# A change to a kernel

A Trainium2 kernel in Tile. Each change is traced through the code before it is run; then its result is given, and at the end why.

## The inputs

From the reference program:

~~~python
D_MODEL = 1024
BATCH = 1
SEQ = 1024
DEPTH = 2
CTX_LEN = 256
GRID_W = 64
N_EVEN = (DEPTH + 1) // 2
N_ODD = DEPTH // 2
NORM_EPS = 1e-6
F32 = jnp.float32
LRU_WIDTH = D_MODEL
LRU_HEADS = 8
LRU_HEAD_DIM = LRU_WIDTH // LRU_HEADS
LRU_CONV = 4
LRU_C = 8.0
S5_WIDTH = D_MODEL // 2
S5_GROUP = 16
S5_GROUPS = S5_WIDTH // S5_GROUP
S5_STATE = 64
S5_DT_MIN = 1e-3
S5_DT_MAX = 1e-1
EVEN_SPLITS = (LRU_WIDTH, 2 * LRU_WIDTH, 2 * LRU_WIDTH + S5_WIDTH)
EVEN_IN = 2 * LRU_WIDTH + 2 * S5_WIDTH
EVEN_MIX = LRU_WIDTH + S5_WIDTH
MLA_HEADS = 8
MLA_Q_RANK = 384
MLA_KV_RANK = 256
MLA_NOPE = 128
MLA_ROPE = 64
MLA_V = 128
MLA_WIDTH = MLA_HEADS * MLA_V
MLA_SPLITS = (MLA_Q_RANK, MLA_Q_RANK + MLA_KV_RANK, MLA_Q_RANK + MLA_KV_RANK + MLA_ROPE)
MLA_IN = MLA_Q_RANK + MLA_KV_RANK + MLA_ROPE + MLA_WIDTH
MLA_SCALE = 1.0 / math.sqrt(MLA_NOPE + MLA_ROPE)
ROPE_AXIS = MLA_ROPE // 2
ROPE_BASE = 10000.0
Q_BLOCK = 128
kernel_name = 'hybrid_rglru_s5_mla_prefix_dit'
~~~

The reference program's inputs, by name, type and shape:

~~~text
x: float32 [1, 1024, 1024]
c: float32 [1, 1024]
ctx: float32 [1, 256, 1024]
c_ctx: float32 [1024]
norm_g: float32 [2, 1024]
mod_w: float32 [2, 1024, 3072]
mod_b: float32 [2, 3072]
ev_w_in: float32 [1, 1024, 3072]
lru_conv_w: float32 [1, 4, 1024]
lru_conv_b: float32 [1, 1024]
lru_wr: float32 [1, 2, 8, 128, 128]
lru_br: float32 [1, 2, 1024]
lru_wi: float32 [1, 2, 8, 128, 128]
lru_bi: float32 [1, 2, 1024]
lru_lam: float32 [1, 2, 1024]
s5_lam_re: float32 [1, 2, 32, 64]
s5_lam_im: float32 [1, 2, 32, 64]
s5_log_dt: float32 [1, 2, 32, 64]
s5_b_re: float32 [1, 2, 32, 64, 16]
s5_b_im: float32 [1, 2, 32, 64, 16]
s5_c_re: float32 [1, 2, 32, 16, 64]
s5_c_im: float32 [1, 2, 32, 16, 64]
s5_d: float32 [1, 32, 16]
s5_glu_w: float32 [1, 512, 512]
s5_glu_b: float32 [1, 512]
ev_w_out: float32 [1, 1536, 1024]
mla_w_in: float32 [1, 1024, 1728]
mla_q_norm: float32 [1, 384]
mla_w_uq: float32 [1, 384, 1536]
mla_kv_norm: float32 [1, 256]
mla_w_ukv: float32 [1, 256, 2048]
mla_w_out: float32 [1, 1024, 1024]
final_g: float32 [1024]
~~~

## The kernel

This version passes the check below. Parts that the changes do not touch are left out, as marked.

~~~python
import math
from contextlib import ExitStack
import numpy as np
import concourse.bass as bass
import concourse.tile as tile
from concourse import mybir
F32 = mybir.dt.float32
F32R = mybir.dt.float32r
AF = mybir.ActivationFunctionType
ALU = mybir.AluOpType
PSUM = bass.MemoryType.PSUM
DRAM = bass.MemoryType.DRAM
NCTX, NLAT, NT = 256, 1024, 1280
BLK = ((0, 256), (256, 512), (768, 512))
SEG = ((0, 256, 1), (256, 1024, 0))
CH, NCH = 8, 160
EXT = NCH + 32
MAGIC = 1.5 * 2.0 ** 23
TWO_PI = float(np.float32(6.283185))
ONE_PI = TWO_PI / 2
INV_2PI = 1.0 / (2.0 * math.pi)
C1 = 6.28125
C2 = float(np.float32(np.round((2 * math.pi - C1) * 2 ** 21) / 2 ** 21))
C3 = 2 * math.pi - C1 - C2
EPS = 1e-6
SCALE = 1.0 / math.sqrt(192.0)
def shape_constants():
# ... lines 28 to 36 left out
    c = np.arange(NCH)[None, :]
    tau = np.where(d == 0, c, np.where(c < 32, 31 - c, 191 - c)).astype(np.float32)
    dmask = np.zeros((4, 2, 16, 16), np.float32)
    dmask[:, 0] = np.eye(16)
    inv = np.float32(10000.0) ** (-np.arange(0, 32, 2, dtype=np.float32) / np.float32(32))
    t = np.arange(NLAT)
    row = (t // 64).astype(np.float32)[:, None] * inv
    col = (t % 64).astype(np.float32)[:, None] * inv
    cosr, sinr = [], []
    for a in (row, col):
        cosr += [np.cos(a).T, np.cos(a).T]
        sinr += [-np.sin(a).T, np.sin(a).T]
    cosr, sinr = np.concatenate(cosr, 0), np.concatenate(sinr, 0)
    rope = np.stack([np.concatenate([cosr, cosr], 0), np.concatenate([sinr, sinr], 0)], 1)
    return {
# ... lines 52 to 57 stand in the diff
            lru_wi, lru_bi, lru_lam, s5_lam_re, s5_lam_im, s5_log_dt, s5_b_re, s5_b_im, s5_c_re, s5_c_im,
            s5_d, s5_glu_w, s5_glu_b, ev_w_out, mla_w_in, mla_q_norm, mla_w_uq, mla_kv_norm, mla_w_ukv,
            mla_w_out, final_g):
    def chan(a):
        return a.reshape(*a.shape[:-1], -1, 128)
    def wtiles(w, n=128):
        k, m = w.shape
        return w.reshape(k // 128, 128, m // n, n).transpose(2, 1, 0, 3)
    def states(a):
        return a[0].transpose(0, 2, 1).reshape(128, 32)
    out = {}
    out["xT"] = np.concatenate([ctx[0], x[0]], 0).T.reshape(8, 128, NT)
# ... lines 70 to 76 left out
    out["w_in"] = wtiles(ev_w_in[0])
    out["lru"] = np.concatenate([
# ... lines 79 to 82 left out
    out["gate_w"] = np.stack([lru_wr[0], lru_wi[0]], 1).reshape(4, 8, 128, 128).transpose(1, 2, 0, 3)
# ... lines 84 to 104 left out
class Kernel:
    def __init__(self, ctx, tc, t):
        self.tc, self.nc, self.t = tc, tc.nc, t
        self.const = ctx.enter_context(tc.tile_pool(name="const", bufs=1))
        self.dram = ctx.enter_context(tc.tile_pool(name="dram", bufs=1, space=DRAM))
        self.n = 0
        self.last = self.extra = None
        self.vk = "g", 3
    def pool(self, name, side="left"):
        return self.tc.alloc_tile_pool(name=name, bufs=1, side=side, reuse_waits="tile")
    def tl(self, pool, shape, tag, bufs, dtype=F32):
        self.n += 1
        return pool.tile(shape, dtype, name=f"{tag}_{self.n}", tag=tag, bufs=bufs)
    def big(self, shape=(128, NT), dtype=F32, name="b"):
        self.n += 1
        return self.slots.tile(list(shape), dtype, name=f"{name}_{self.n}", tag="big", bufs=11)
    def far(self, shape=(128, NT), dtype=F32, name="f"):
        self.n += 1
        return self.rslots.tile(list(shape), dtype, name=f"{name}_{self.n}", tag="far", bufs=16)
    def more(self, shape=(128, NT), dtype=F32, name="m"):
        if self.extra is None:
            return self.big(shape, dtype, name)
        self.n += 1
        return self.extra.tile(list(shape), dtype, name=f"{name}_{self.n}", tag="more", bufs=7)
    def bslot(self, shape=(128, NT), dtype=F32, name="s"):
        self.n += 1
        return self.bp.tile(list(shape), dtype, name=f"{name}_{self.n}", tag="b", bufs=8)
    def bank(self, shape, tag, bufs):
        n = math.prod(shape[1:])
        p = self.tl(self.ps, [128, 512], tag, bufs)[:, 0:n]
        if len(shape) == 2:
            return p
        names = "abc"[:len(shape) - 1]
        return p.rearrange(f"p ({' '.join(names)}) -> p {' '.join(names)}", **dict(zip(names, shape[1:])))
    def split(self, raw, pool, tag, bufs, shape):
        nc = self.nc
        self.n += 1
        hi = pool.tile(shape, F32R, name=f"{tag}_hi_{self.n}", tag=tag + "h", bufs=bufs)
        nc.scalar.copy(hi, raw)
        lo = pool.tile(shape, F32R, name=f"{tag}_lo_{self.n}", tag=tag + "l", bufs=bufs)
        nc.vector.tensor_sub(lo, raw, hi.bitcast(F32))
        return hi, lo
    def weights(self, src, k, n=128):
        return self.weight_parts(self.raw_weights(src, k, n))
    def raw_weights(self, src, k, n=128):
        self.n += 1
        raw = self.wp.tile([128, k, n], F32, name=f"wraw_{self.n}", tag="wraw", bufs=1)
        self.nc.sync.dma_start(raw, src)
        return raw
    def weight_parts(self, raw):
        return self.split(raw, self.wp, "w", 2, list(raw.shape))
# ... lines 156 to 159 left out
    def mm3(self, out, w, x, start, stop):
        mm = self.nc.tensor.matmul
        mm(out, w[0], x[0], start=start, stop=False)
        mm(out, w[0], x[1], start=False, stop=False)
        mm(out, w[1], x[0], start=False, stop=stop)
    def table(self, *a, **k):
        if self.last is None:
            self.last = self.nc.scalar.activation(*a, **k)
        else:
            with self.tc.issue_after(self.last.ins):
                self.last = self.nc.scalar.activation(*a, **k)
# ... lines 171 to 176 left out
    def set_const(self):
# ... lines 178 to 182 left out
        self.half_pi = c.tile([128, 1], F32, name="half_pi")
# ... lines 184 to 192 left out
    def mod_load(self, runs, alloc):
        nc, t = self.nc, self.t
        tiles = []
        for j in range(4):
            m = alloc([128, 2, 512], name="mw")
            c0 = 0
            for layer, part, k0, nk in runs:
                a = part * 1024 + 128 * k0
                nc.sync.dma_start(m[:, :, c0:c0 + 128 * nk],
                                  t["mod_w"][layer, 256 * j:256 * j + 256, a:a + 128 * nk].rearrange("(a p) c -> p a c", a=2))
                c0 += 128 * nk
            tiles.append(m)
        return tiles
    def mod_unit(self, runs, tiles, alloc, tag="s5", bufs=2):
        nc = self.nc
        pm = self.bank([128, 512], tag, bufs)
        for kt in range(8):
            g = 32 * (kt % 4)
            nc.tensor.matmul(pm[g:g + 32, :], self.cs[:, kt, :], tiles[kt // 2][:, kt % 2], start=(kt < 4), stop=(kt >= 4))
        row = alloc([128, 512], name="mrow")
        nc.vector.tensor_copy(row, pm)
        pt = self.bank([128, 4, 2], tag, bufs)
        for cc in range(4):
            nc.tensor.matmul(pt[:, cc], row[:, 128 * cc:128 * cc + 128], self.sel, start=True, stop=True)
        c0 = 0
        for layer, part, k0, nk in runs:
            for i in range(2):
                nc.vector.tensor_add(self.mod[layer, part][:, i, k0:k0 + nk], pt[:, c0:c0 + nk, i],
                                     self.mod_b[:, layer, part, k0:k0 + nk])
            c0 += nk
# ... lines 223 to 229 left out
        for ps, s, z in banks:
            nc.scalar.activation(r[:, s:s + z], ps, AF.Ln, bias=self.eps, scale=1.0 / n)
        for ps, s, z in banks:
# ... lines 233 to 239 left out
    def column_sums(self, acc, n=NT, tag="g", bufs=3):
        blocks = BLK if n == NT else [(s, min(512, n - s)) for s in range(0, n, 512)]
        banks = []
# ... lines 243 to 247 left out
    def token_rstd(self, acc, n, chans, tag="g", bufs=3):
        nc = self.nc
        nb = n // 128
        ps = self.bank([128, nb], tag, bufs)
# ... lines 252 to 254 left out
    def rstd_of(self, ps, chans):
# ... lines 256 to 259 left out
        nc.scalar.activation(e, ps, AF.Sqrt, bias=self.eps, scale=1.0 / chans)
# ... lines 261 to 266 left out
        hi, lo = (parts[:, i, 0:nb] for i in range(2))
# ... lines 268 to 270 left out
    def spread(self, rstd, tag="g", bufs=3):
        parts, n = rstd
        banks = []
# ... lines 274 to 282 left out
    def s5_small(self):
        nc, t, c, sp = self.nc, self.t, self.const, self.sp
        tt, ts, stt = nc.vector.tensor_tensor, nc.vector.tensor_scalar, nc.vector.scalar_tensor_tensor
# ... lines 286 to 288 left out
        self.s5_rho = c.tile([128, 32], F32, name="s5rho")
        self.s5_u8 = c.tile([128, 32], F32, name="s5u8")
# ... lines 291 to 299 left out
        NP = 19
        v = sp.tile([128, 32, NP], F32, name="s5v", tag="vx", bufs=4)
        w = sp.tile([128, 32, NP], F32, name="s5w", tag="vx", bufs=4)
        bc = lambda a, k: a.unsqueeze(2).to_broadcast([128, 32, k])
# ... lines 304 to 310 left out
        sn = sp.tile([128, 32, NP], F32, name="s5sin")
        hs = sp.tile([128, 32, NP], F32, name="s5half")
        nc.scalar.activation(sn, v, AF.Sin, scale=TWO_PI)
        nc.scalar.activation(hs, v, AF.Sin, scale=ONE_PI)
# ... lines 315 to 342 left out
        for k, b in enumerate((b_r, b_i)):
            nc.sync.dma_start(b, t["s5bc"][:, k])
        f_r, f_i = bc(fr, 16), bc(fi, 16)
        for k, (p, q, op) in enumerate(((b_r, b_i, ALU.subtract), (b_i, b_r, ALU.add))):
# ... lines 347 to 351 left out
    def s5_weights(self, Pre, Pim, bb, ccp):
        nc, sp = self.nc, self.sp
        tt, stt = nc.vector.tensor_tensor, nc.vector.scalar_tensor_tensor
        scr = self.s5scr = self.dram.tile([16, 128, 4, 2, 128], F32, name="s5scr")
        seq = self.s5seq = self.dram.tile([32, 16, 256], F32, name="s5seq")
        vx = lambda *shape: self.tl(sp, [128, *shape], "vx", 4)
        b4 = lambda a, m: a.unsqueeze(2).to_broadcast([128, 4, m, 16])
        p4 = lambda a: a.unsqueeze(3).to_broadcast([128, 4, a.shape[2], 16])
        for Q in range(8):
            gs = slice(4 * Q, 4 * Q + 4)
            if Q % 4 == 0:
                Kt = self.tl(sp, [128, 4, 144], "s5K", 1)
                pads = []
                for k in range(2):
                    p = self.tl(sp, [128, 16, 32], "pad", 2)
                    nc.gpsimd.memset(p, 0.0)
                    hg = slice(4 * Q, 4 * Q + 16)
                    nc.vector.tensor_copy(p[0:64, :, 0:16], bb[0:64, k, hg])
                    nc.vector.tensor_copy(p[64:128, :, 16:32], bb[64:128, k, hg])
                    pads.append(p)
            for k in range(2):
                V, x = vx(4, 8, 16), vx(4, 8, 16)
                pr, pi = p4(Pre[:, gs, 0:8]), p4(Pim[:, gs, 0:8])
                tt(V, pr, b4(bb[:, k, gs], 8), ALU.mult)
                nc.gpsimd.tensor_tensor(x, pi, b4(bb[:, 1 - k, gs], 8), ALU.mult)
                tt(V, V, x, ALU.subtract if k == 0 else ALU.add)
                pt = self.bank([128, 4, 128], "s5", 2)
                for g in range(4):
                    nc.tensor.transpose(pt[:, g], V[:, g].rearrange("p j h -> p (j h)"), self.ident)
                st = self.tl(sp, [128, 4, 128], "st", 2)
# ... lines 382 to 387 stand in the diff
                pr, pi = p4(Pre[:, gs, 8:17]), p4(Pim[:, gs, 8:17])
                tt(C, pr, b4(ccp[:, k, gs], 9), ALU.mult)
                nc.gpsimd.tensor_tensor(x, pi, b4(ccp[:, 1 - k, gs], 9), ALU.mult)
                if k == 0:
                    tt(C, C, x, ALU.subtract)
                else:
                    stt(C, C, -1.0, x, ALU.mult, ALU.subtract)
                for b in range(2):
# ... lines 396 to 401 stand in the diff
                o = pk[32 * g4:32 * g4 + 32]
                for k in range(2):
                    C = Cs[k][:, g4].rearrange("p m h -> p (m h)")
                    nc.tensor.matmul(o[:, 16:144], pads[k][:, g % 16], C[:, 16:144], start=(k == 0), stop=(k == 1))
                for k in range(2):
                    both = bb[:, k, g:g + 2].rearrange("p g h -> p (g h)")
                    nc.tensor.matmul(o[:, 0:16], both, Cs[k][:, g4, 0], start=(k == 0), stop=(k == 1))
            nc.scalar.copy(Kt[:, Q % 4], pk)
            stt(Kt[:, Q % 4, 0:16], self.dmask, self.s5d[:, Q:Q + 1], Kt[:, Q % 4, 0:16], ALU.mult, ALU.add)
            if Q % 4 == 3:
                dst = seq[4 * Q - 12:4 * Q + 4].rearrange("(q g) h n -> g h q n", g=4)
# ... lines 413 to 416 left out
            yield
    def start(self, outs):
        nc, t = self.nc, self.t
        mp = self.pool("mod0")
        mw = lambda shape, name: self.tl(mp, shape, name, 8)
        unit = lambda part, u: ((0, part, 4 * u, 4),)
        xt, xp, self.n0 = [], [], []
        def load_x(n):
            for kt in range(len(xt), len(xt) + n):
                x = self.big([128, NT], name="xT")
                nc.sync.dma_start(x, t["xT"][kt])
                xt.append(x)
        def raw(nt, alloc=None):
            if not alloc:
                return self.raw_weights(t["w_in"][nt], 8)
            r = alloc([128, 8, 128], name="wraw")
            nc.sync.dma_start(r, t["w_in"][nt])
            return r
        def products(w, p, src, kt):
            for b, (s, z) in enumerate(BLK):
                self.mm3(p[b], (w[0][:, kt], w[1][:, kt]), tuple(a[:, s:s + z] for a in src[kt]), kt == 0, kt == 7)
        def pair(ws, src):
            ps = [[], []]
            for i in range(10):
                for n, tag in enumerate(("mm", "g")):
# ... lines 442 to 447 left out
        def x_parts(kt):
            x = xt[kt]
            hi, lo = self.far(dtype=F32R, name="xhi"), self.far(dtype=F32R, name="xlo")
# ... lines 451 to 464 left out
        def n_parts(kt):
            x = xt[kt]
            hi, lo = self.far(dtype=F32R, name="n0hi"), self.far(dtype=F32R, name="n0lo")
# ... lines 468 to 479 left out
        def shifted(w, o, dst):
# ... lines 481 to 483 left out
            bias = self.tl(self.const, [128, 2], "bias0", 2)
# ... lines 485 to 489 left out
        with self.tc.manual_schedule():
# ... lines 491 to 493 left out
            raws = [raw(16)]
# ... lines 495 to 506 left out
            ws = [self.weight_parts(raws[0])]
            acc = self.big([128, NT], name="acc0")
            run = pair(ws, xp)
            for kt in range(8):
# ... lines 511 to 517 left out
                if kt < 7:
                    ps = next(run)
# ... lines 520 to 525 left out
            next(run)
            rs = self.big([128, NT], name="rs0")
            for p, s, z in self.spread(rstd, "s5", 2):
                nc.scalar.copy(rs[:, s:s + z], p)
            next(run)
            o = [scaled(ps[0])]
            parts = self.const.tile([128, 2, 8, 2], F32R, name="shparts")
            for u in range(2):
                self.mod_unit(unit(0, u), m[2 + u], self.row)
            o.append(scaled(ps[1]))
            shT = sh.rearrange("p i k -> p k i")
            nc.scalar.copy(parts[:, 0], shT)
# ... lines 538 to 540 left out
            next(run)
            shifted(ws[0], o[0], outs[0])
            w2[1] = self.weight_parts(raw19)
            raws = [raw(0)]
            next(run)
            shifted(ws[1], o[1], outs[1])
            w3 = [self.weight_parts(raws[0]), None]
            raws.append(raw(1))
            normed(0)
            for i in range(8):
                ps = next(run)
                if i == 5:
                    o = [scaled(ps[0])]
                    shifted(w2[0], o[0], outs[2])
                if i == 7:
                    o.append(scaled(ps[1]))
                    shifted(w2[1], o[1], outs[3])
                    w3[1] = self.weight_parts(raws[1])
                else:
                    normed(i + 1)
                n_parts(i)
            mp.release()
            self.gp = self.pool("gw")
            self.sp = self.pool("setup")
# ... lines 565 to 577 stand in the diff
        ws = [self.weights(self.t["w_in"][nt], 8) for nt in nts]
        ps = [[self.bank([128, z], tag, 3) for _, z in BLK] for tag, _ in zip(("mm", "g"), nts)]
        def part(w, p, b, kt):
            s, z = BLK[b]
            self.mm3(p[b], (w[0][:, kt], w[1][:, kt]), tuple(a[:, s:s + z] for a in self.n0[kt]), kt == 0, kt == 7)
        if len(nts) == 1:
            for b in range(3):
                for kt in range(8):
                    part(ws[0], ps[0], b, kt)
        else:
            for kt in range(8):
                for w, p in zip(ws, ps):
                    for b in range(3):
                        part(w, p, b, kt)
        for evac, p in zip(evacs, ps):
            for b, (s, z) in enumerate(BLK):
                evac(p[b], s, z)
        return ps
    def fill(self, n=1):
        for _ in range(n):
            if self.fillers:
                self.raw_in(*self.fillers.pop(0))
    def raw_in(self, nt, out):
        nc = self.nc
        self.w_in((nt,), (self.raw_evac(out),))
    def raw_evac(self, out):
        def evac(p, s, z):
            o = self.row((128, z))
            self.nc.scalar.copy(o, p)
            self.nc.sync.dma_start(out[:, s:s + z], o)
        return evac
    def lru_prep(self):
        nc = self.nc
        lam = self.lru[:, :, 5:7]
        sp = self.big([128, 4, 8, 2], name="lrusp")
        e, s, s2, q = (sp[:, i] for i in range(4))
        tt, ts, stt = nc.vector.tensor_tensor, nc.vector.tensor_scalar, nc.vector.scalar_tensor_tensor
        nc.scalar.activation(e, lam, AF.Abs)
        nc.scalar.activation(e, e, AF.Exp, scale=-1.0)
        ts(s, e, 2.0, None, ALU.add)
        nc.vector.reciprocal(s, s)
        tt(s, s, e, ALU.mult)
        tt(s2, s, s, ALU.mult)
        ts(q, s2, 1.0 / 17, 1.0 / 15, ALU.mult, ALU.add)
        for k in (13, 11, 9, 7, 5, 3, 1):
            tt(q, q, s2, ALU.mult)
            ts(q, q, 1.0 / k, None, ALU.add)
        tt(q, q, s, ALU.mult)
        ts(e, lam, -1.0, 0.0, ALU.mult, ALU.max)
        stt(q, q, 2.0, e, ALU.mult, ALU.add)
# ... lines 628 to 761 stand in the diff
        for i in range(4):
            y = self.big(name="yg")
            nc.sync.dma_start(y, self.ydr[128 * i:128 * i + 128].rearrange("p j c -> p (j c)"))
            nc.scalar.activation(y, y, AF.Gelu_apprx_tanh)
            ys.append((y, *self.split_big(y, alloc=self.bslot if i < 3 else self.big)))
    def s5_glu(self):
        nc = self.nc
        by_chunk = lambda a: a.rearrange("p (c j) -> p j c", j=CH)
        ys, gbs = self.ys, []
        for i in range(4):
            gb = self.big(name="gb")
            nc.sync.dma_start(gb, self.gbdr[128 * i:128 * i + 128])
            nc.scalar.activation(gb, gb, AF.Silu)
            gbs.append(by_chunk(gb))
        for i in range(4):
            w = self.weights(self.t["glu_w"][i], 4)
            g = self.big(name="glu")
            for s, z in BLK:
                p = self.bank([128, z], "g", 3)
                for kt in range(4):
                    self.mm3(p, (w[0][:, kt], w[1][:, kt]), (ys[kt][1][:, s:s + z], ys[kt][2][:, s:s + z]), kt == 0, kt == 3)
                nc.scalar.activation(g[:, s:s + z], p, AF.Sigmoid, bias=self.gains[:, 29 + i:30 + i])
            nc.vector.tensor_mul(g, g, ys[i][0])
            nc.vector.tensor_mul(gbs[i], g.rearrange("p (j c) -> p j c", j=CH), gbs[i])
            self.mix[8 + i] = self.split_big(gbs[i].rearrange("p j c -> p c j").rearrange("p c j -> p (c j)"), alloc=self.bslot if i < 3 else self.big)
    def mix_a(self, h):
        nc = self.nc
        m, g = self.big(name="mixa"), self.big(name="ga")
        nc.sync.dma_start(m, self.mixdr[h])
        nc.sync.dma_start(g, self.gadr[h])
        nc.scalar.activation(g, g, AF.Silu)
        nc.vector.tensor_mul(m, m, g)
        self.mix[h] = self.split_big(m, alloc=self.far)
    def split_big(self, m, width=NT, alloc=None):
        nc, alloc = self.nc, alloc or self.big
        hi = alloc([128, width], F32R, name="hi")
        nc.scalar.copy(hi, m)
# ... lines 799 to 805 stand in the diff
        self.gbdr = dr("gbdr", [512, NT])
        self.mixdr, self.gadr, self.x1dr = (dr(n, [8, 128, NT]) for n in ("mixdr", "gadr", "x1dr"))
        self.rp = self.pool("rows")
        self.slots = self.pool("L")
# ... lines 810 to 843 stand in the diff
        self.s5_act()
        self.fill(len(self.fillers) - 2)
        last = [self.fillers.pop(0) for _ in range(2)]
        evs = [self.raw_evac(o) for _, o in last]
        self.w_in([nt for nt, _ in last], evs)
        for h in range(8):
            self.mix_a(h)
        self.s5_glu()
        self.out0()
    def out0(self):
# ... lines 854 to 856 left out
        acc = self.bslot([128, NT], name="acc1")
        for dt in range(8):
            ws = [self.weights(self.t["w_out"][dt, :, 6 * i:6 * i + 6], 6) for i in range(2)]
            xr = self.big([128, NT], name="xr")
            nc.sync.dma_start(xr, self.t["xT"][dt])
            ps = [self.bank([128, z], "g" if dt % 2 else "mm", 3) for _, z in BLK]
            for n, w in enumerate(ws):
                for p, (s, z) in zip(ps, BLK):
                    for k in range(6):
                        x = self.mix[6 * n + k]
                        self.mm3(p, (w[0][:, k], w[1][:, k]), tuple(a[:, s:s + z] for a in x), n + k == 0, n * k == 5)
            for p, (s, z), i in zip(ps, BLK, (1, 0, 0)):
                nc.vector.scalar_tensor_tensor(xr[:, s:s + z], p, gt[:, i, dt:dt + 1], xr[:, s:s + z], ALU.mult, ALU.add)
# ... lines 870 to 872 left out
            elif dt == 7:
# ... lines 874 to 876 left out
            else:
                sq = self.big([128, NT], name="sq1")
                nc.scalar.activation(sq, xr, AF.Square)
                nc.vector.tensor_add(acc, acc, sq)
            if dt < 6:
                self.mod_unit(runs[dt], self.mod_load(runs[dt], self.big), self.row)
# ... lines 883 to 888 left out
    def norm1(self):
# ... lines 890 to 892 left out
        for dt in range(8):
            al = self.far if dt < 6 else self.big
            hi = al([128, NT + 2], F32R, name="n1hi")
            lo = al([128, NT + 2], F32R, name="n1lo")
# ... lines 897 to 906 left out
    def proj1(self, nt, lat, spread=False, alloc=None):
# ... lines 908 to 911 left out
        bias = self.wp.tile([128, 2], F32, name=f"bias{nt}", tag="bias", bufs=4)
# ... lines 913 to 917 left out
        ps = [self.bank([128, z], "mm", 3) for _, z in blocks]
# ... lines 919 to 922 left out
        for b, kt in order:
# ... lines 924 to 926 left out
        for p, (s, z) in zip(ps, blocks):
            if s <= 256 < s + z:
                nc.vector.tensor_copy(bias, p[:, 256 - s:258 - s])
            for a, b in ((s, min(s + z, 256)), (max(s, 258), s + z)):
                if a < b:
                    t0 = a - (2 if a >= 258 else 0)
                    nc.vector.tensor_mul(o[:, t0 - off:t0 - off + b - a], p[:, a - s:b - s], self.rstd1[:, t0:t0 + b - a])
        return o, bias
    def low_rank(self, nts, lat, alloc=None):
# ... lines 936 to 939 left out
        for m, nt in enumerate(nts):
            o, bias = self.proj1(nt, lat, alloc=alloc)
# ... lines 942 to 973 left out
    def layer1(self):
# ... lines 975 to 978 left out
        kr, bias = self.proj1(0, False, True)
# ... lines 980 to 997 left out
    def gate1(self, h):
        g, bias = self.proj1(6 + h, True)
        self.nc.scalar.activation(g, g, AF.Silu, bias=bias[:, 1:2])
        self.nc.gpsimd.dma_start(self.gdr[h], g)
    def queries(self):
# ... lines 1003 to 1010 left out
        for j in range(0, 12, 2):
            w = self.weights(self.t["w_uq"][j // 2], 6)
            for i in range(2):
                nt = Q_ORDER[j + i]
# ... lines 1015 to 1037 left out
    def load_q(self, h):
        nc = self.nc
        halves = [slice(c, c + NLAT // 2) for c in (0, NLAT // 2)]
        raw = self.qraw()
# ... lines 1042 to 1046 left out
        yield [lambda e=e: part(e) for e in halves]
# ... lines 1048 to 1056 left out
        yield [lambda e=e: part_r(e) for e in halves]
# ... lines 1058 to 1061 left out
        return sg, self.big([128, NLAT], name="oh")
# ... lines 1063 to 1084 left out
    def attention(self):
# ... lines 1086 to 1090 left out
        mm = nc.tensor.matmul
        def products(u, e, d, s, z):
            h, p_ = u
            k, q, qr, _, _ = st[h]
            hb = 64 * (h % 2)
            c0 = 256 * p_ + 128 * e
# ... lines 1097 to 1102 left out
        class Unit:
            def __init__(x, u):
                x.u = u
                x.sm = [self.tl(self.at2, [128, 12], "sm", 6) for _ in range(2)]
                x.S = [[None] * 3 for _ in range(2)]
                x.P = [None] * 2
                x.hi, x.lo, x.pt = [None] * 5, [None] * 5, [None] * 5
                x.pv, x.left = None, 30
# ... lines 1111 to 1113 left out
            def C(x):
                c = self.bank([128, 2, 256], "Sc", 1)
                for e in range(2):
                    x.S[e][0] = c[:, e]
                    products(x.u, e, x.S[e][0], 0, 256)
            def T(x, e, n):
                nc.vector.reduce_max(x.sm[e][:, n:n + 1], x.S[e][n], axis=mybir.AxisListType.X)
            def E(x, e):
                sm = x.sm[e]
                nc.vector.reduce_max(sm[:, 3:4], sm[:, 0:3], axis=mybir.AxisListType.X)
                nc.vector.tensor_scalar(sm[:, 4:5], sm[:, 3:4], -SCALE, None, ALU.mult)
                x.P[e] = self.bslot(name="P") if e and x.u[0] else self.big(name="P")
                for n, (s, z) in enumerate(BLK):
                    nc.scalar.activation(x.P[e][:, s:s + z], x.S[e][n], AF.Exp, bias=sm[:, 4:5], scale=SCALE,
                                         accum_out=sm[:, 5 + n:6 + n])
            def N(x, e):
                sm = x.sm[e]
                nc.vector.reduce_sum(sm[:, 8:9], sm[:, 5:8], axis=mybir.AxisListType.X)
                nc.vector.reciprocal(sm[:, 9:10], sm[:, 8:9])
                nc.vector.tensor_scalar(x.P[e], x.P[e], sm[:, 9:10], None, ALU.mult)
# ... lines 1134 to 1143 left out
            def R(x, t):
                nc.vector.tensor_sub(x.lo[t], x.pt[t], x.hi[t].bitcast(F32))
# ... lines 1146 to 1151 left out
            def W(x, t):
                for i in range(2):
                    for v in vs[x.u[0] // 2][2 * t + i]:
                        x.weigh(v, x.hi[t][:, i])
            def V(x, t):
                for i in range(2):
                    x.weigh(vs[x.u[0] // 2][2 * t + i][0], x.lo[t][:, i])
# ... lines 1159 to 1165 left out
        turn = [(w[0], tuple(map(int, w[1:-1])), int(w[-1])) for w in
                "R42 L020 C0 X0 T000 V32 L010 T020 F11 T010 F01 W42 R11 E00 R01 L120 V42 L110 Z2 F21 W11 V11 T100 T120 T110 "
                "F31 W01 W21 E10 R21 R31 V01 V21 N00 N10 X0 F41 Y0 W31 Y0".split()]
# ... lines 1169 to 1174 left out
            def split(n):
                w[n] = self.weight_parts(raw.pop(n))
# ... lines 1177 to 1223 left out
        raws = {}
# ... lines 1225 to 1294 left out
        (r, _, _), = self.spread(rstd, "pv", 1)
# ... lines 1296 to 1301 left out
        half, parts = slice(0, 512), (slice(0, 256), slice(256, 512))
        raws = {}
# ... lines 1304 to 1335 left out
    def release(self):
        self.at2.release()
        self.at1.release()
        self.bp.release()
        self.slots.release()
        self.rp.release()
        self.wp.release()
def program(tc, t, upto=None):
    with ExitStack() as ctx:
        k = Kernel(ctx, tc, t)
        for phase in ((k.layer0, k.layer1), (k.attention, k.release)):
            with tc.tile_pool(name="ps", bufs=1, space=PSUM, reuse_waits="tile") as k.ps:
# ... lines 1348 to 1360 left out
~~~

## The check

Each version is built for the chip and then run in the instruction-level simulator with its race detector on. The run must end, and the outputs must be finite and agree with the reference within bounds. A version can fail by a data race, a semaphore race, a deadlock, NaN or inf, wrong values, a read of memory that it has not written, or a refusal by the build. The simulator fills memory that was never written with NaN and refuses most reads of bytes that still belong to an earlier tile. Tile gives a tile its slot at its first write; tiles of one tag take their slots in the order in which the code first writes them, while other ready work may be reordered; a deadlock over slots is found when the kernel is built.

## Change 1, to the kernel above

~~~diff
--- before.py
+++ after.py
@@ -52,6 +52,17 @@
         "ident": ident, "sel": np.tile(np.eye(32, 2, dtype=np.float32), (4, 1)), "kpow": kpow, "tau": tau,
         "dmask": dmask.reshape(128, 16), "rope": rope.astype(np.float32),
     }
+BATCH_TURNS = (2, 2, 2, 3, 3, 3, 4, 4, 4, 5, 5, 6, 6, 6, 7, 7)
+TURN0 = ("U00 U10 W0 V00 G000 P0 E0 V10 G010 P0 E0 E0 G100 U0- U1- P0 W0 E0 E0 G110 P0 A00 A10 M00 E0 E0 P0 H00 H10 M10 E0 E0 "
+         "E0 V0- Q00 Q10 P0 W0 E0 E0 B00 E0 E0 V1- D00 E0 N00 E0 E0")
+TURN1 = ("G000 U0- U1- P0 B11 D11 E0 N11 G010 P0 E0 E0 Y1 G100 P0 W0 E0 E0 G110 P0 C0- C1- C2- A00 A10 M00 E0 E0 P0 I- H00 H10 M10 E0 E0 "
+         "E0 V0- Q00 Q10 P0 W0 E0 E0 B00 E0 E0 V1- D00 E0 N00 E0 E0")
+TURN = ("G000 U0- U1- k00 P0 B11 D11 N11 o21 l10 a00 G010 P0 s00 Y1 W0 G100 r00 k10 P0 d00 M00 G110 P0 o00 l20 a10 A00 A10 C0- s10 C1- C2- r10 k20 P0 "
+        "d10 I- V0- H00 H10 M10 o10 l0- a20 P0 s20 Q00 Q10 W0 V1- B00 r20 D00 N00 t0- d20 t1- t2-")
+TURN2 = "l00 t00 " + TURN.replace("P0", "P0 t10", 1).replace("G010", "t20 G010", 1)
+TURN7 = TURN.replace("U0- U1- ", "").replace("C0-", "R0").replace("C1- C2- ", "").replace("I- V0-", "R0 R0").replace("V1-", "R0")
+TURN8 = "B11 D11 N11 o21 Y1"
+TURNS = (TURN0, TURN1, TURN2, TURN, TURN, TURN, TURN, TURN7, TURN8)
 Q_ORDER = (8, 0, 1, 9, 2, 3, 10, 4, 5, 11, 6, 7)
 ROPE_ORDER = np.concatenate([np.arange(0, 16), np.arange(32, 48), np.arange(16, 32), np.arange(48, 64)])
 def lay_out(x, c, ctx, c_ctx, norm_g, mod_w, mod_b, ev_w_in, lru_conv_w, lru_conv_b, lru_wr, lru_br,
@@ -382,6 +393,7 @@
                 nc.scalar.copy(st, pt)
                 nc.gpsimd.dma_start(scr[2 * Q:2 * Q + 2, :, k].rearrange("b p g n -> p b g n"),
                                     st.rearrange("p (b g) n -> p b g n", b=2))
+                yield
             Cs = []
             for k in range(2):
                 C, x = vx(4, 9, 16), vx(4, 9, 16)
@@ -396,6 +408,7 @@
                     nc.sync.dma_start(scr[2 * Q + b, :, 2 + k],
                                       C[:, 2 * b:2 * b + 2, 1:9].rearrange("p g m h -> p g (m h)"))
                 Cs.append(C)
+            yield
             pk = self.bank([128, 144], "s5", 2)
             for g4 in range(4):
                 g = 4 * Q + g4
@@ -565,13 +578,13 @@
             self.lru_prep()
             small = self.s5_small()
             run = pair(w3, self.n0)
-            us = {}
+            self.xa, self.us = {}, {}
             for i in range(10):
                 ps = next(run)
                 if i == 7:
-                    us[0] = self.convolve(0, ps[0])
-            us[1] = self.convolve(1, ps[1])
-        return us, self.s5_weights(*small)
+                    self.convolve(0, ps[0])
+            self.convolve(1, ps[1])
+        return self.s5_weights(*small)
     def row(self, shape=(128, 512), name="row"):
         return self.tl(self.rp, list(shape), "row", 2)
     def w_in(self, nts, evacs=()):
@@ -628,134 +641,226 @@
         self.lru_s = self.const.tile([128, 2, 8, 2], F32, name="lrus")
         ts(self.lru_s[:, 0], q, -8.0, None, ALU.mult)
         ts(self.lru_s[:, 1], q, 4.0, None, ALU.mult)
+    def conv_in(self, h, p, b):
+        s, z = BLK[b]
+        if b == 0:
+            self.xa[h], self.us[h] = self.big(name="xa"), [self.big(name="u")]
+        self.nc.scalar.copy(self.xa[h][:, s:s + z], p)
+        self.nc.scalar.activation(self.us[h][0][:, s:s + z], p, AF.Identity, bias=self.lru[:, h, 4:5], scale=self.lru[:, h, 2:3])
+    def conv_tap(self, h, i):
+        k, d = ((0, -2), (1, -1), (3, 1))[i]
+        x, u = self.xa[h], self.us[h][0]
+        for s, z, _ in SEG:
+            a, b = s + max(0, -d), s + z - max(0, d)
+            self.nc.vector.scalar_tensor_tensor(u[:, a:b], x[:, a + d:b + d], self.lru[:, h, k:k + 1], u[:, a:b], ALU.mult, ALU.add)
+    def conv_parts(self, h):
+        del self.xa[h]
+        self.us[h] += self.split_big(self.us[h][0])
     def convolve(self, h, banks):
-        nc = self.nc
-        x = self.big([128, NT], name="xa")
-        u = self.big([128, NT], name="u")
-        cw = lambda k: self.lru[:, h, k:k + 1]
-        for p, (s, z) in zip(banks, BLK):
-            nc.scalar.copy(x[:, s:s + z], p)
-            nc.scalar.activation(u[:, s:s + z], p, AF.Identity, bias=cw(4), scale=cw(2))
-        stt = nc.vector.scalar_tensor_tensor
-        for s, z, _ in SEG:
-            for k, d in ((0, -2), (1, -1), (3, 1)):
-                a, b = s + max(0, -d), s + z - max(0, d)
-                stt(u[:, a:b], x[:, a + d:b + d], cw(k), u[:, a:b], ALU.mult, ALU.add)
-        return u, self.split_big(u)
-    def head_in(self, h):
-        return self.convolve(h, self.w_in((h,))[0])
-    def head_mix(self, h, u, us):
-        nc = self.nc
-        stt, scan = nc.vector.scalar_tensor_tensor, nc.vector.tensor_tensor_scan
-        ri = []
-        for d in range(2):
-            raw = self.tl(self.gp, [128, 2, 128], "gwraw", 2)
-            nc.sync.dma_start(raw, self.t["gate_w"][h, :, 2 * d:2 * d + 2])
-            gw = self.split(raw, self.gp, "gw", 2, [128, 2, 128])
-            slot = self.more if d else self.big
-            r, i = slot(name="r"), slot(name="i")
-            for q, o in ((0, r), (1, i)):
+        for b, p in enumerate(banks):
+            self.conv_in(h, p, b)
+        for i in range(3):
+            self.conv_tap(h, i)
+        self.conv_parts(h)
+    def s5t(self, shape, tag, bufs=1):
+        return self.tl(self.sp, shape, tag, bufs)
+    def recurrences(self, steps):
+        nc = self.nc
+        stt, scan, tt, ts = (nc.vector.scalar_tensor_tensor, nc.vector.tensor_tensor_scan, nc.vector.tensor_tensor,
+                             nc.vector.tensor_scalar)
+        rv = lambda v, s, z: v[:, s:s + z][:, ::-1]
+        class Head:
+            def __init__(x, h):
+                x.h, x.r, x.i, x.a, x.raw, x.gw = h, {}, {}, {}, {}, {}
+            def U(x, d):
+                x.raw[d] = self.tl(self.gp, [128, 2, 128], "gwraw", 2)
+                nc.sync.dma_start(x.raw[d], self.t["gate_w"][x.h, :, 2 * d:2 * d + 2])
+            def V(x, d):
+                x.gw[d] = self.split(x.raw.pop(d), self.gp, "gw", 2, [128, 2, 128])
+            def G(x, d, q):
+                o = (x.i if q else x.r)[d] = self.big(name="ri"[q])
+                hi, lo = self.us[x.h][1:]
                 for s, z in BLK:
                     p = self.bank([128, z], "g", 3)
-                    self.mm3(p, (gw[0][:, q], gw[1][:, q]), tuple(a[:, s:s + z] for a in us), True, True)
+                    self.mm3(p, (x.gw[d][0][:, q], x.gw[d][1][:, q]), (hi[:, s:s + z], lo[:, s:s + z]), True, True)
                     k = 7 + 2 * d + q
-                    self.table(o[:, s:s + z], p, AF.Sigmoid, bias=self.lru[:, h, k:k + 1])
-            ri.append((r, i))
-        ab = []
-        for d in range(2):
-            a = self.more(name="a")
-            self.table(a, ri[d][0], AF.Exp, scale=self.lru_s[:, 0, h, d:d + 1])
-            ab.append(a)
-        for d in range(2):
-            self.table(ri[d][0], ri[d][0], AF.Tanh, scale=self.lru_s[:, 1, h, d:d + 1])
-        for d in range(2):
-            self.table(ri[d][0], ri[d][0], AF.Sqrt)
-        hs = []
-        for d in range(2):
-            (r, i), a = ri[d], ab[d]
-            nc.gpsimd.tensor_mul(i, i, u)
-            stt(i, a, 1.0, i, ALU.add, ALU.mult)
-            nc.vector.tensor_mul(i, i, r)
-            if d == 0:
-                scan(r, a, i, 0.0, ALU.mult, ALU.add)
-            else:
-                rv = lambda v, s, z: v[:, s:s + z][:, ::-1]
-                scan(rv(r, 0, NCTX), rv(a, 0, NCTX), rv(i, 0, NCTX), 0.0, ALU.mult, ALU.add)
-                scan(rv(r, NCTX, NLAT), rv(a, NCTX, NLAT), rv(i, NCTX, NLAT), r[:, 0:1], ALU.mult, ALU.add)
-            hs.append(r)
-        nc.gpsimd.tensor_add(hs[0], hs[0], hs[1])
-        nc.gpsimd.dma_start(self.mixdr[h], hs[0])
-    def s5t(self, shape, tag, bufs=1):
-        return self.tl(self.sp, shape, tag, bufs)
-    def s5_tables(self, b):
-        nc = self.nc
-        tt, ts = nc.vector.tensor_tensor, nc.vector.tensor_scalar
-        v = self.s5t([128, 2, NCH], "y")
-        cos = self.s5t([128, 2, NCH], "cos", 2)
-        sn = self.s5t([128, 2, 2, NCH], "sin", 2)
-        gs = slice(2 * b, 2 * b + 2)
-        tt(v, self.s5_u8[:, gs].unsqueeze(2).to_broadcast([128, 2, NCH]),
-           self.tau.unsqueeze(1).to_broadcast([128, 2, NCH]), ALU.mult)
-        ts(cos, v, MAGIC, -MAGIC, ALU.add, ALU.add)
-        tt(v, v, cos, ALU.subtract)
-        nc.scalar.activation(cos, v, AF.Abs)
-        self.table(sn[:, 0], v, AF.Sin, scale=TWO_PI)
-        self.table(cos, cos, AF.Sin, scale=-TWO_PI, bias=self.half_pi)
-        nc.gpsimd.tensor_scalar(sn[:, 1], sn[:, 0], -1.0, None, ALU.mult)
-        return cos, sn
-    def s5_batch(self, b, cos, sn):
-        nc = self.nc
-        tt, scan = nc.vector.tensor_tensor, nc.vector.tensor_tensor_scan
-        w = self.s5t([128, 5, 2, 128], "s5wt", 2)
-        nc.sync.dma_start(w[:, 0:4], self.s5scr[b])
-        for g in range(2):
-            a = self.s5seq[2 * b + g]
-            nc.sync.dma_start(w[:, 4, g], bass.AP(a.tensor, a.offset + 16, [[16, 8], [256, 16], [1, 128]]))
-        U = self.s5t([128, 2, NCH], "U", 2)
-        for g in range(2):
-            c0 = (2 * b + g) * 16
-            nc.sync.dma_start(U[:, g], self.udr[c0:c0 + 16].rearrange("h j c -> j h c"))
-        t2 = self.s5t([128, 2, 2, NCH], "t2")
-        rho, G = self.s5t([128, 2, EXT], "rho"), self.s5t([128, 2, 2, EXT], "G")
-        S = G[:, :, :, 0:NCH]
-        H = self.s5t([128, 4 * EXT + 2], "H")
-        half = self.s5_rho[:, 2 * b:2 * b + 2].unsqueeze(2).to_broadcast([128, 2, EXT])
-        nc.gpsimd.tensor_tensor(rho, half, half, ALU.add)
-        nc.gpsimd.memset(rho[0:64, :, 0:1], 0.0)
-        nc.gpsimd.memset(rho[64:128, :, EXT - 1:EXT], 0.0)
-        for g in range(2):
-            p = self.bank([128, 2, NCH], "s5", 2)
-            for k in range(2):
-                nc.tensor.matmul(p[:, k], w[:, k, g], U[:, g], start=True, stop=True)
-            tt(t2[:, :, g], sn[:, :, g], p[:, ::-1], ALU.mult)
-            tt(S[:, :, g], p, cos[:, g].unsqueeze(1).to_broadcast([128, 2, NCH]), ALU.mult)
-        tt(S, S, t2, ALU.add)
-        nc.gpsimd.tensor_copy(G[:, :, :, NCH:EXT], G[:, :, :, 0:32])
-        fl = lambda a: a.rearrange("p g c -> p (g c)")
-        n = 2 * EXT
-        for k in range(2):
-            a = n * k
-            scan(H[0:64, 2 + a:2 + a + n], fl(rho)[0:64], fl(G[:, k])[0:64], 0.0, ALU.mult, ALU.add)
-            scan(H[64:128, a:a + n][:, ::-1], fl(rho)[64:128][:, ::-1], fl(G[:, k])[64:128][:, ::-1], 0.0, ALU.mult, ALU.add)
-        Hv = H[:, 1:1 + 4 * EXT].rearrange("p (k g c) -> p k g c", k=2, g=2)
-        nc.gpsimd.memset(Hv[0:64, :, :, 0:1], 0.0)
-        nc.gpsimd.memset(Hv[64:128, :, :, EXT - 1:EXT], 0.0)
-        nc.gpsimd.tensor_copy(Hv[64:128, :, :, 0:32], Hv[64:128, :, :, NCH:EXT])
-        Hn = Hv[:, :, :, 0:NCH]
-        tt(t2, sn[:, ::-1], Hn[:, ::-1], ALU.mult)
-        R = S
-        tt(R, Hn, cos.unsqueeze(1).to_broadcast([128, 2, 2, NCH]), ALU.mult)
-        tt(R, R, t2, ALU.add)
-        p = self.bank([128, 2, NCH], "s5", 2)
-        for g in range(2):
-            nc.tensor.matmul(p[:, g], w[:, 4, g], U[:, g], start=True, stop=False)
-            nc.tensor.matmul(p[:, g], w[:, 2, g], R[:, 0, g], start=False, stop=False)
-            nc.tensor.matmul(p[:, g], w[:, 3, g], R[:, 1, g], start=False, stop=True)
-        y = self.s5t([128, 2, NCH], "y")
-        nc.scalar.copy(y, p)
-        for g in range(2):
-            c0 = (2 * b + g) * 16
-            nc.sync.dma_start(self.ydr[c0:c0 + 16].rearrange("h j c -> j h c"), y[:, g])
+                    nc.scalar.activation(o[:, s:s + z], p, AF.Sigmoid, bias=self.lru[:, x.h, k:k + 1])
+            def A(x, d):
+                x.a[d] = self.big(name="a")
+                nc.scalar.activation(x.a[d], x.r[d], AF.Exp, scale=self.lru_s[:, 0, x.h, d:d + 1])
+            def H(x, d):
+                nc.scalar.activation(x.r[d], x.r[d], AF.Tanh, scale=self.lru_s[:, 1, x.h, d:d + 1])
+            def Q(x, d):
+                nc.scalar.activation(x.r[d], x.r[d], AF.Sqrt)
+            def M(x, d):
+                nc.gpsimd.tensor_mul(x.i[d], x.i[d], self.us[x.h][0])
+            def B(x, d):
+                stt(x.i[d], x.a[d], 1.0, x.i[d], ALU.add, ALU.mult)
+            def D(x, d):
+                nc.vector.tensor_mul(x.i[d], x.i[d], x.r[d])
+            def N(x, d):
+                r, a, i = x.r[d], x.a[d], x.i[d]
+                if d == 0:
+                    scan(r, a, i, 0.0, ALU.mult, ALU.add)
+                else:
+                    scan(rv(r, 0, NCTX), rv(a, 0, NCTX), rv(i, 0, NCTX), 0.0, ALU.mult, ALU.add)
+                    scan(rv(r, NCTX, NLAT), rv(a, NCTX, NLAT), rv(i, NCTX, NLAT), r[:, 0:1], ALU.mult, ALU.add)
+            def Y(x):
+                nc.gpsimd.tensor_add(x.r[0], x.r[0], x.r[1])
+                nc.gpsimd.dma_start(self.mixdr[x.h], x.r[0])
+            def C(x, i):
+                self.conv_tap(x.h, i)
+            def I(x):
+                self.conv_parts(x.h)
+        class Batch:
+            def __init__(x, b):
+                x.b = b
+            def t(x):
+                v = self.s5t([128, 2, NCH], "y")
+                x.cos = self.s5t([128, 2, NCH], "cos", 4)
+                x.sin = self.s5t([128, 2, NCH], "sin", 4)
+                gs = slice(2 * x.b, 2 * x.b + 2)
+                tt(v, self.s5_u8[:, gs].unsqueeze(2).to_broadcast([128, 2, NCH]),
+                   self.tau.unsqueeze(1).to_broadcast([128, 2, NCH]), ALU.mult)
+                ts(x.cos, v, MAGIC, -MAGIC, ALU.add, ALU.add)
+                tt(x.sin, v, x.cos, ALU.subtract)
+                nc.scalar.activation(x.cos, x.sin, AF.Abs)
+                nc.scalar.activation(x.sin, x.sin, AF.Sin, scale=TWO_PI)
+                nc.scalar.activation(x.cos, x.cos, AF.Sin, scale=-TWO_PI, bias=self.half_pi)
+            def l(x):
+                w = x.w = self.s5t([128, 5, 2, 128], "s5wt", 2)
+                nc.sync.dma_start(w[:, 0:4], self.s5scr[x.b])
+                for g in range(2):
+                    a = self.s5seq[2 * x.b + g]
+                    nc.sync.dma_start(w[:, 4, g], bass.AP(a.tensor, a.offset + 16, [[16, 8], [256, 16], [1, 128]]))
+                x.U = self.s5t([128, 2, NCH], "U", 2)
+                for g in range(2):
+                    c0 = (2 * x.b + g) * 16
+                    nc.sync.dma_start(x.U[:, g], self.udr[c0:c0 + 16].rearrange("h j c -> j h c"))
+            def k(x):
+                x.rho = self.s5t([128, 2, EXT], "rho")
+                half = self.s5_rho[:, 2 * x.b:2 * x.b + 2].unsqueeze(2).to_broadcast([128, 2, EXT])
+                nc.gpsimd.tensor_tensor(x.rho, half, half, ALU.add)
+                nc.gpsimd.memset(x.rho[0:64, :, 0:1], 0.0)
+                nc.gpsimd.memset(x.rho[64:128, :, EXT - 1:EXT], 0.0)
+            def a(x):
+                x.p = [self.bank([128, 2, NCH], "s5", 2) for _ in range(2)]
+                for g in range(2):
+                    for k in range(2):
+                        nc.tensor.matmul(x.p[g][:, k], x.w[:, k, g], x.U[:, g], start=True, stop=True)
+            def s(x):
+                x.t2 = self.s5t([128, 2, 2, NCH], "t2")
+                x.G = self.s5t([128, 2, 2, EXT], "G")
+                S = x.G[:, :, :, 0:NCH]
+                for g in range(2):
+                    tt(x.t2[:, :, g], x.sin[:, g].unsqueeze(1).to_broadcast([128, 2, NCH]), x.p[g][:, ::-1], ALU.mult)
+                    tt(S[:, :, g], x.p[g], x.cos[:, g].unsqueeze(1).to_broadcast([128, 2, NCH]), ALU.mult)
+                tt(S[:, 0], S[:, 0], x.t2[:, 0], ALU.add)
+                tt(S[:, 1], S[:, 1], x.t2[:, 1], ALU.subtract)
+                nc.gpsimd.tensor_copy(x.G[:, :, :, NCH:EXT], x.G[:, :, :, 0:32])
+            def r(x):
+                H = self.s5t([128, 4 * EXT + 2], "H")
+                fl = lambda a: a.rearrange("p g c -> p (g c)")
+                n = 2 * EXT
+                for k in range(2):
+                    a = n * k
+                    scan(H[0:64, 2 + a:2 + a + n], fl(x.rho)[0:64], fl(x.G[:, k])[0:64], 0.0, ALU.mult, ALU.add)
+                    scan(H[64:128, a:a + n][:, ::-1], fl(x.rho)[64:128][:, ::-1], fl(x.G[:, k])[64:128][:, ::-1], 0.0, ALU.mult, ALU.add)
+                Hv = H[:, 1:1 + 4 * EXT].rearrange("p (k g c) -> p k g c", k=2, g=2)
+                nc.gpsimd.memset(Hv[0:64, :, :, 0:1], 0.0)
+                nc.gpsimd.memset(Hv[64:128, :, :, EXT - 1:EXT], 0.0)
+                nc.gpsimd.tensor_copy(Hv[64:128, :, :, 0:32], Hv[64:128, :, :, NCH:EXT])
+                x.H = Hv[:, :, :, 0:NCH]
+            def d(x):
+                bc = lambda a: a.unsqueeze(1).to_broadcast([128, 2, 2, NCH])
+                tt(x.t2, bc(x.sin), x.H[:, ::-1], ALU.mult)
+                R = x.R = x.G[:, :, :, 0:NCH]
+                tt(R, x.H, bc(x.cos), ALU.mult)
+                tt(R[:, 0], R[:, 0], x.t2[:, 0], ALU.subtract)
+                tt(R[:, 1], R[:, 1], x.t2[:, 1], ALU.add)
+            def o(x):
+                p = self.bank([128, 2, NCH], "s5", 2)
+                for g in range(2):
+                    nc.tensor.matmul(p[:, g], x.w[:, 4, g], x.U[:, g], start=True, stop=False)
+                    nc.tensor.matmul(p[:, g], x.w[:, 2, g], x.R[:, 0, g], start=False, stop=False)
+                    nc.tensor.matmul(p[:, g], x.w[:, 3, g], x.R[:, 1, g], start=False, stop=True)
+                y = self.s5t([128, 2, NCH], "y")
+                nc.scalar.copy(y, p)
+                for g in range(2):
+                    c0 = (2 * x.b + g) * 16
+                    nc.scalar.dma_start(self.ydr[c0:c0 + 16].rearrange("h j c -> j h c"), y[:, g])
+        gates = [(20 + i, self.gbdr[128 * i:128 * i + 128]) for i in range(4)] + [(8 + h, self.gadr[h]) for h in range(8)]
+        tiles = []
+        for n in range(8):
+            tiles += [(n + 1, None)] if 0 < n < 7 else [gates.pop(0)]
+            tiles.append(gates.pop(0))
+        self.fillers = gates
+        raws, ws = [], []
+        def load_tile():
+            if load_tile.n < len(tiles):
+                raws.append(self.raw_weights(self.t["w_in"][tiles[load_tile.n][0]], 8))
+                load_tile.n += 1
+        load_tile.n = 0
+        class Tiles:
+            n = b = 0
+            def W(x):
+                if raws:
+                    ws.append(self.weight_parts(raws.pop(0)))
+                    load_tile()
+            def P(x):
+                if x.n == len(tiles):
+                    return
+                nt, out = tiles[x.n]
+                s, z = BLK[x.b]
+                p = self.bank([128, z], "mm", 3)
+                w = ws[0]
+                for kt in range(8):
+                    self.mm3(p, (w[0][:, kt], w[1][:, kt]), tuple(a[:, s:s + z] for a in self.n0[kt]), kt == 0, kt == 7)
+                if out is None:
+                    self.conv_in(nt, p, x.b)
+                else:
+                    o = self.row((128, z))
+                    nc.scalar.copy(o, p)
+                    nc.scalar.dma_start(out[:, s:s + z], o)
+                x.b = (x.b + 1) % 3
+                if x.b == 0:
+                    x.n += 1
+                    ws.pop(0)
+            def E(x):
+                next(steps, None)
+            def R(x):
+                if x.mods:
+                    x.mods.pop(0)()
+        heads = [Head(h) for h in range(8)]
+        batches = [Batch(b) for b in range(16)]
+        of_turn = {}
+        for b in batches:
+            of_turn.setdefault(BATCH_TURNS[b.b], []).append(b)
+        stream = Tiles()
+        stream.mods = []
+        for u in range(2):
+            r = ((0, 2, 4 * u, 4),)
+            ld = []
+            stream.mods += [lambda r=r, ld=ld: ld.extend(self.mod_load(r, self.big)),
+                            lambda r=r, ld=ld: self.mod_unit(r, ld, self.row, "g", 3)]
+        with self.tc.manual_schedule():
+            load_tile()
+            for n, turn in enumerate(TURNS):
+                if n == 2:
+                    self.sp.release()
+                    self.sp = self.pool("sp")
+                for w in turn.split():
+                    k, a, age = w[0], tuple(map(int, w[1:-1])), -1 if w[-1] == "-" else int(w[-1])
+                    if k in "WPER":
+                        getattr(stream, k)()
+                    elif k.islower():
+                        bs = of_turn.get(n - age, [])
+                        if a[0] < len(bs):
+                            getattr(bs[a[0]], k)()
+                    else:
+                        h = n - age
+                        if (2 if k in "CI" else 0) <= h < 8:
+                            getattr(heads[h], k)(*a)
     def s5_act(self):
         nc = self.nc
         self.ys = ys = []
@@ -799,7 +904,7 @@
         lo = alloc([128, width], F32R, name="lo")
         nc.vector.tensor_sub(lo, m, hi.bitcast(F32))
         return hi, lo
-    def layer0(self):
+    def layer0(self, upto=False):
         nc, tc = self.nc, self.tc
         dr = lambda name, shape: self.dram.tile(shape, F32, name=name)
         self.udr, self.ydr = (dr(n, [512, CH, NCH]) for n in ("udr", "ydr"))
@@ -810,34 +915,11 @@
         self.wp = self.pool("wp", "right")
         self.rslots = self.pool("n0", "right")
         urows = lambda d, i: d[128 * i:128 * i + 128]
-        us, step = self.start([urows(self.udr, i) for i in range(4)])
-        gbs = [(20 + i, urows(self.gbdr, i)) for i in range(4)]
-        gas = [(8 + h, self.gadr[h]) for h in range(8)]
-        self.fillers = gbs + gas
+        steps = self.start([urows(self.udr, i) for i in range(4)])
         self.mix = [None] * 12
-        b = 0
-        for h in range(8):
-            self.head_mix(h, *us.pop(h))
-            if h + 2 < 8:
-                us[h + 2] = self.head_in(h + 2)
-            if h < 2:
-                r = ((0, 2, 4 * h, 4),)
-                self.mod_unit(r, self.mod_load(r, self.big), self.row)
-            if h < 3:
-                for _ in range(2 if h else 4):
-                    next(step)
-            if h == 2:
-                self.sp.release()
-                self.sp = self.pool("sp")
-                tabs = [self.s5_tables(b) for b in range(2)]
-            if h > 2:
-                for b in range(3 * h - 9, 3 * h - 6):
-                    self.s5_batch(b, *tabs[b])
-                    if b < 14:
-                        tabs.append(self.s5_tables(b + 2))
-                self.fill()
-        self.fill()
-        self.s5_batch(15, *tabs[15])
+        self.recurrences(steps)
+        if upto:
+            return
         self.sp.release()
         self.gp.release()
         self.bp = self.pool("B")
~~~

### Trace

1. The hunks in order.
 - Turn tables: `BATCH_TURNS` and the `TURN*` strings.
 - `s5_weights`: two more `yield`s per Q.
 - `start`: fills `self.xa` and `self.us`, and returns only the generator.
 - `convolve` is split into `conv_in`, `conv_tap`, `conv_parts` (tag `big`, 11 slots).
 - `head_mix`, `s5_tables` and `s5_batch` become `Head`, `Batch` and `Tiles`, run under `manual_schedule`. Tags: `gwraw`, `gw`, `big`, `cos`/`sin` (now 4 slots each), `y`, `s5wt`, `U`, `t2`, `rho`, `G`, `H`, `wraw`, `w`, `row`; banks `g` 3, `mm` 3, `s5` 2.
 - `layer0`: calls `recurrences`, then releases `sp` and `gp`.

2. Generator count. Each Q yields twice in the first `k` loop, once after `Cs`, once at the end: 4 × 8 = 32. `TURN0` holds 17 `E0` and `TURN1` holds 17, so 34. All work is traced by the 32nd, before `self.sp.release()` at n = 2. `next(steps, None)` absorbs the surplus. `self.s5scr` and `self.s5seq` are set at the first `E0`, long before `l00` in turn 2.

3. Weight stream. `load_tile()` puts tile 0 in `wraw`. `TURN0`: `W0`, three `P0`, `W0`, three `P0`, `W0`. `TURN1`, `TURN2`, `TURN` and `TURN7` have six `P0` and two `W0` each. In `TURN` the first `W0` comes after the second `P0`, when `ws` holds one entry, so two live pairs meet `bufs` 2. `ws.pop(0)` follows every third `P0`, and the last `W0` of the turn finds `ws` empty. Eight turns give 48 `P0` = 16 tiles × 3 blocks. In `TURN7` the last `W0` finds `raws` empty and does nothing.

4. Does every gate tile get stored? `tiles` pops 2 gates at n = 0, one each at n = 1..6, two at n = 7: 10 of 12. `self.fillers = gates` keeps 2, so `self.fill(len(self.fillers) - 2)` is `fill(0)` and `last` takes both. Closed.

5. Convolution of head n+1 in turn n. The three blocks come from the first three `P0`. `C0-` follows the fourth `P0` in `TURN1` and `TURN`; `I-` follows `C2-`. The guard `2 if k in "CI"` admits h = 2..7, made by tiles `(n + 1, None)` for n = 1..6. Heads 0 and 1 come from `start`. Taps now run outside segments, but each element still receives -2, -1, +1 in that order, and segments are disjoint.

6. `big` slots. Start of turn 0: u, hi, lo for two heads, 6. `G000`, `G010`, `G100`, `G110` take it to 10. Head 0's hi and lo then die, 8; `A00 A10` make 10.
 Start of turn n ≥ 1: u, hi, lo of head n plus r0, r1, i1, a1 of head n-1, 7. `G000` 8; first `P0` adds xa and u, 10; `N11` leaves 8; `G010` 9; `Y1` leaves 7; `G100` 8; `G110` 9, then 7; `A00 A10` 9; `I-` follows xa's last tap, so hi and lo make 10. `M10` and `N00` bring it back to 7. All are within 11.

7. Turn 7 is the tight one. `R0` after `A10` runs `mod_load`, four `big` tiles. Live then: u, r0, i0, r1, i1, a0, a1 = 7, and head 6 ended at `Y1`. Total 11 of 11. The next `R0` is `mod_unit`, which frees four; the third loads four more, the fourth consumes them. It fits exactly, and four `R0` match four entries of `mods`.

8. Would retained Python references such as `x.r` and `self.us` hold slots? The removed code kept every table in `tabs` with `cos` at `bufs` 2 and passed, so lifetime follows accesses. A strict ring of 11 would make xa wait on the previous r0, which lives until the later `Y1`; the allocator is described as taking from a free pool, so that order is not imposed.

9. Gate weights. `V0-` comes after `G010` of the head whose `gw` slot 0 it reuses; `V1-` after `G110`. `U0- U1-` come after the previous raws were popped by `V`. Next turn's `G000` and `G100` read the pairs made. Closed.

10. S5 batch, index 0 / 1 / 2 in one turn.
 - `s5wt`, `U`: `l10` after `o21`, `l20` after `o00`, `l0-` after `o10`. Two live at most.
 - `G` (also `R`): `s10` after `o00`, `s20` after `o10`, `s00` after `o21`.
 - `t2`: each `s` after the previous `d`.
 - `H`: `r10` after `d00`, `r20` after `d10`, next `r00` after `d20`.
 - `rho`: `k10` after `r00`, `k20` after `r10`, next `k00` after `r20`.
 - `s5` banks: `a` fills two, `s` empties them before any `o`, and `o` empties its own.
 - `cos`/`sin`: `t0-` precedes `d20`, two live; 4 suffice.
 Turns 5 and 7 have two batches; `a[0] < len(bs)` skips index 2. Both batches of turn 7 finish with `o00` and `o10` inside it. `TURN2` supplies `l00`, `t00`, `t10`, `t20` before their `a`/`s` consumers. Every batch gets all eight methods once.

11. Signs. Formerly `sn[:, 1]` was -sin: S0 = p0·cos + sin·p1, S1 = p1·cos - sin·p0. Now t2 = sin·p[::-1], with ADD on index 0 and SUBTRACT on index 1: the same. On return, R0 = H0·cos - sin·H1, R1 = H1·cos + sin·H0, matching the old `sn[:, ::-1]`. In `t`, `Abs` reads `x.sin` before `Sin` overwrites it, both on ScalarE with tracked dependencies.

12. Head order. A (from sigmoid r), then H overwrites r, then Q; B after A and M; D after Q and B; N after D. For d = 1 the B, D, N run next turn as `B11 D11 N11`, then `Y1`; `TURN8` does head 7. The second scan reads `r[:, 0:1]` after the first wrote it.

13. Engines and names. GpSimd operands are all SBUF, as the Trainium skill's PSUM page requires. DMAs added on `nc.scalar` are plain HWDGE copies from SBUF. Batch methods are lower case and clash with none of `b, cos, sin, w, U, rho, p, t2, G, H, R`; Head's capitals do not meet `r, i, a, h`.

14. Space. The `sp` pool: `y` 1280, `cos` 5120, `sin` 5120, `s5wt` 10240, `U` 2560, `t2` 2560, `rho` 1536, `G` 3072, `H` 3104 = 34592 bytes, up 2560. With `big` 56672, `far` 82432, `wp` 20608, rows 4096, `gw` 6144 that is 204544 of about 208 KiB, leaving about 8300 for constants whose full list is left out. The `setup` pool in the same place shows `vx` 9728, sin and half 4864, K 2304, pad 4096, st 4096, bb and ccp about 8192: 33280 before small tiles. It appears at least as large and fits, though this is not provable.

15. Weighing. No order, slot or value fault was found. The riskiest new access is the `mod_load` of turn 7, which needs the eleventh `big` slot; `Y1` and `G110` earlier in `TURN7` free what it needs. The remaining doubts are the unseen constants' space and the allocator's slot choice. The forecast is a pass.

Verdict before the run: it passes the check (chance of passing: 85 in 100).

### Result

The version passed the check.

## Why change 1 passed

A near version deadlocked:

~~~text
DeadlockException: Deadlock detected!
Tile wraw_847_5245 (needed by I-5246, InstDMACopy from kernel.py::163) is waiting for a slot of tag 'wraw' of pool 'wp' (bufs=1); all of that tag's slots are held by wraw_797_4979.
Tile w_hi_798_4981 (needed by I-4982, InstTensorCopy from kernel.py::154) is waiting for a slot of tag 'wh' of pool 'wp' (bufs=2); all of that tag's slots are held by w_hi_743_4663, w_hi_796_4975.
Tile s5_764_4793 (needed by I-4794, InstMatmult from kernel.py::222) is waiting for a slot of tag 's5' of pool 'ps' (bufs=2); all of that tag's slots are held by s5_760_4783, s5_761_4784.
[cut]
~~~

From that version to this one:

~~~diff
--- before.py
+++ after.py
@@ -61,5 +61,5 @@
         "d10 I- V0- H00 H10 M10 o10 l0- a20 P0 s20 Q00 Q10 W0 V1- B00 r20 D00 N00 t0- d20 t1- t2-")
 TURN2 = "l00 t00 " + TURN.replace("P0", "P0 t10", 1).replace("G010", "t20 G010", 1)
-TURN7 = TURN.replace("U0- U1-", "R0").replace("C0-", "R0").replace("C2-", "R0").replace("I-", "R0")
+TURN7 = TURN.replace("U0- U1- ", "").replace("C0-", "R0").replace("C1- C2- ", "").replace("I- V0-", "R0 R0").replace("V1-", "R0")
 TURN8 = "B11 D11 N11 o21 Y1"
 TURNS = (TURN0, TURN1, TURN2, TURN, TURN, TURN, TURN, TURN7, TURN8)
@@ -843,5 +843,5 @@
             ld = []
             stream.mods += [lambda r=r, ld=ld: ld.extend(self.mod_load(r, self.big)),
-                            lambda r=r, ld=ld: self.mod_unit(r, ld, self.row)]
+                            lambda r=r, ld=ld: self.mod_unit(r, ld, self.row, "g", 3)]
         with self.tc.manual_schedule():
             load_tile()
~~~

It holds because `mod_unit` never asks for an `s5` bank while a batch holds both. `a` takes two banks of tag `s5` (2 slots), and only the VectorE reads of `s` free them. In `TURN7` the word that replaces `C0-` stands between `a10` and `s10`. Here it is the first `R0`, a `mod_load`, which takes no bank. The first `mod_unit` comes at `R0 R0`, after `d10`, and takes `"g", 3`.

In the near version `U0- U1-` was the first `R0`, so `C0-` became `mod_unit`, with its default tag `s5`. The names fit: after `a10` takes s5_760 and s5_761, `A00` and `A10` number two `a` tiles, and the next tile is s5_764, the one that waits (I-4794, a matmul). Under `manual_schedule` its `tensor_copy(row, pm)` is ahead of `s10` on VectorE, while `s10` alone frees the banks: a cycle. The message gives the full slots; the VectorE link is read from the code. The `wraw` and `wh` waits are likely downstream. Whether the tag or the move alone would have sufficed: not run.

On a chip. No chip run of this version is shown, and a pass in the simulator leaves that open.

The trace in hindsight. The forecast was right. Step 10 did most of the work, ordering `a`, `s` and `o` on the two `s5` banks; its bank line leaves out `mod_unit`. Step 7 says what each of the four `R0` does and counts 7 + 4 = 11 `big` slots correctly, yet does not say which PSUM bank `mod_unit` takes, so the actual risk went unchecked. Recounted: 34 `E0` against 32 yields, 48 `P0`, 34592 and 204544 bytes. Two counts in the trace are loose, without changing its conclusions. Step 1's "two more `yield`s per Q" holds for statements, while three more run per Q, as step 2 counts. Step 10's "two live" for `cos`/`sin` holds at `t0-`, but after `t2-`, when the next turn has three batches, three are live, still within 4 slots. Step 8 (slot lifetimes) and step 14 (unseen constants and setup tiles) rested partly on inference; the result settles that this version builds and fits.

To carry over. When a helper that takes a PSUM bank is slotted into a hand-ordered schedule, check its tag against what is held at that word, and whether its own evacuation stands ahead, on the same engine, of the reads that would free the bank.
